# A change to a kernel

A Trainium2 kernel in raw Bass. Each change is traced through the code before it is run; then its result is given, and at the end why.

## The inputs

From the reference program:

~~~python
D_MODEL = 1024
BATCH = 1
SEQ = 256
DEPTH = 2
N_MOD = 6
EPS = 1e-6
SSM_EXPAND = 2
SSM_D_INNER = SSM_EXPAND * D_MODEL
SSM_HEAD_DIM = 64
SSM_HEADS = SSM_D_INNER // SSM_HEAD_DIM
SSM_GROUPS = 4
SSM_STATE = 128
SSM_CONV = 4
SSM_CHUNK = 128
SSM_CONV_DIM = SSM_D_INNER + 2 * SSM_GROUPS * SSM_STATE
ATT_HEAD_DIM = 64
ATT_KV_HEADS = D_MODEL // ATT_HEAD_DIM
ATT_PATTERNS = ((128, 1), (512, 4), (2048, 16))
ATT_GROUPS = len(ATT_PATTERNS)
ATT_Q_HEADS = ATT_GROUPS * ATT_KV_HEADS
ATT_WIDTH = ATT_KV_HEADS * ATT_HEAD_DIM
REL_BUCKETS = 32
REL_MAX_DIST = 2048
HY_SIZES = (SSM_D_INNER, SSM_CONV_DIM, SSM_HEADS, ATT_Q_HEADS * ATT_HEAD_DIM, ATT_WIDTH, ATT_WIDTH)
HY_SPLITS = tuple(int(v) for v in np.cumsum(HY_SIZES)[:-1])
HY_IN_DIM = sum(HY_SIZES)
HY_OUT_DIM = SSM_D_INNER + ATT_WIDTH
CONV_WIDTH = 31
FFN_HIDDEN = -(-8 * D_MODEL // (3 * 256)) * 256
N_EVEN = (DEPTH + 1) // 2
N_ODD = DEPTH // 2
GRID_W = 64
CTX_LEN = 256
N_MIXERS = 2
NORM_EPS = 1e-6
def setup_inputs(seed=0):
    out = dict(first_inputs(seed))
    for name, value in second_inputs(seed + 1).items():
        if name != "x":
            out[name + "_2"] = value
    return out
def setup_inputs(seed=0):
    import zlib
    import numpy as np
    out = dict(_drawn_inputs(seed))
    spreads = {}
    factors = {'hy_conv_b': 8.0,
     'hy_d_skip': 3.451,
     'hy_ssm_norm_g': 4.3,
     'rel_table': 8.0,
     'cv_b_pw1': 8.0,
     'cv_b_dw': 7.63,
     'cv_ln_g': 4.998,
     'cv_ln_b': 8.0,
     'cv_b_pw2': 8.0,
     'norm_g_2': 3.548,
     'rwkv_w1_2': 8.0,
     'rwkv_w2_2': 8.0,
     'rwkv_a0_2': 8.0,
     'rwkv_k_k_2': 3.28,
     'rwkv_k_a_2': 3.434,
     'rwkv_lnx_g_2': 7.622,
     'rwkv_lnx_b_2': 8.0,
     'mla_q_norm_g_2': 8.0,
     'mla_w_qb_2': 3.243,
     'mla_kv_norm_g_2': 8.0}
    for name, (base, spread) in spreads.items():
        noise = np.random.default_rng([zlib.crc32(name.encode()), seed]).standard_normal(out[name].shape)
        drawn = base * np.exp(spread * noise) if base else spread * noise
        out[name] = __import__('jax').numpy.asarray(drawn.astype(out[name].dtype))
    for name, factor in factors.items():
        out[name] = (out[name] * factor).astype(out[name].dtype)
    return out
~~~

## The kernel

This version passes the check below. Parts that the changes do not touch are left out, as marked.

~~~python
import math
from contextlib import ExitStack
import numpy as np
import concourse.bass as bass
from concourse import mybir
F32 = mybir.dt.float32
U8 = mybir.dt.uint8
I32 = mybir.dt.int32
ACT = mybir.ActivationFunctionType
ALU = mybir.AluOpType
AX = mybir.AxisListType.X
P = 128
D = 1024
T = 256
KT = D // P
# ... lines 16 to 51 left out
class Steps:
    def __init__(self, eng, sem, done=0):
        self.eng, self.sem, self.done, self.n = eng, sem, done, 0
    def __call__(self, ins):
        self.n += 1
        ins.then_inc(self.sem, 1)
        self.eng.wait_ge(self.sem, self.done + self.n)
# ... lines 59 to 87 left out
def stage_setup(nc, k, a, cvec):
    with ExitStack() as ctx:
        landed = ctx.enter_context(nc.semaphore("setup_landed"))
        silu_done = ctx.enter_context(nc.semaphore("setup_silu"))
        block = ctx.enter_context(nc.Block())
        @block.sync
        def _(sp):
            sp.dma_start(cvec, a["cvec"][:, 0:D].to_broadcast([P, D])).then_inc(landed, 16)
            for n in range(RING):
                sp.dma_start(k.ring[:, n, :], k.stream[n]).then_inc(k.slot_landed[n], 16)
            sp.dma_start(k.par[:], a["par"]).then_inc(landed, 16)
            sp.dma_start(k.con[:], a["con"]).then_inc(landed, 16)
            sp.dma_start(k.x[:], a["xt"]).then_inc(k.x_landed, 16)
            sp.wait_ge(landed, 48)
        @block.scalar
        def _(act):
            act.wait_ge(landed, 48)
            nc.scalar.activation(cvec, cvec, ACT.Silu).then_inc(silu_done, 1)
# ... lines 106 to 109 left out
        block = ctx.enter_context(nc.Block())
        @block.sync
        def _(sp):
            load_ahead(k, sp, first, RING)
            sp.wait_ge(k.x_landed, 16)
        @block.vector
        def _(dve):
            for j in range(RING):
                wait_slot(k, dve, first + j)
                w = k.ring[:, (first + j) % RING, :]
                for q in range(4):
                    c = 4 * j + q
                    wt = w[:, q * D:(q + 1) * D]
                    ins = mod_tile(nc, wt, wt, vec, out[:, c:c + 1], bias[:, c:c + 1])
                ins.then_inc(k.slot_used, 1)
def keep_warm(k, pe, bank, n):
    for _ in range(n):
# ... lines 127 to 129 left out
def stage_norms(nc, k, jobs, nt, width, name):
    count = len(jobs)
    with ExitStack() as ctx:
# ... lines 133 to 135 left out
        summed = ctx.enter_context(nc.semaphore("norm_summed"))
        step = ctx.enter_context(nc.semaphore("norm_step"))
        rooted = ctx.enter_context(nc.semaphore("norm_rooted"))
        block = ctx.enter_context(nc.Block())
        half = nt // 2
        @block.scalar
        def _(act):
# ... lines 143 to 148 left out
            for n, (src, scale, bias, dst) in enumerate(jobs):
                if bias is not None:
                    act.wait_ge(step, count + 2 * n + 2)
                    for i in range(1, nt, 2):
                        nc.scalar.activation(dst[:, i, :], sq[:, n, i, :], ACT.Identity, bias=bias[:, i:i + 1],
                                             scale=scale[:, i:i + 1])
        @block.tensor
        def _(pe):
            keep_warm(k, pe, 7, 2)
            for n in range(count):
                for i in range(nt):
                    if i == 0:
                        pe.wait_ge(squared, 2 * n + 1)
                    if i == half:
                        pe.wait_ge(squared, 2 * n + 2)
                    mm = pe.matmul(k.psum[n][:, 0:width], const(k, "ones"), sq[:, n, i, :], start=(i == 0),
                                   stop=(i == nt - 1))
                mm.then_inc(summed, 1)
            keep_warm(k, pe, 7, 7 if nt == KT else 4)
# ... lines 168 to 187 left out
        block = ctx.enter_context(nc.Block())
        @block.vector
        def _(dve):
            for out, sc, g in pairs:
                nc.vector.scalar_tensor_tensor(out, sc, 1.0, g, ALU.add, ALU.mult)
# ... lines 193 to 220 left out
        block = ctx.enter_context(nc.Block())
# ... lines 222 to 226 left out
        def _(sp):
            sp.dma_start(wdt[:], a["wdt"]).then_inc(wdt_landed, 16)
            sp.dma_start(rel[:], a["rel_table"]).then_inc(bias_in, 16)
            sp.dma_start(onehot[:], a["bias_onehot"]).then_inc(bias_in, 16)
            sp.dma_start(neg[:], a["bias_neg"]).then_inc(bias_in, 16)
            load_ahead(k, sp, first, NFIRST)
            sp.wait_ge(bias_masked, 1)
            sp.dma_start(table.ap(), flat[:]).then_inc(bias_kept, 16)
            sp.wait_ge(bias_kept, 16)
        @block.gpsimd
        def _(pool):
            pool.dma_start(mod_w, a["mod_rest"][0]).then_inc(mod_landed, 16)
            for j in range(1, NPIECE):
                pool.wait_ge(mod_half, j)
                pool.dma_start(mod_w, a["mod_rest"][j]).then_inc(mod_landed, 16)
# ... lines 242 to 302 left out
        def _(act):
            for n in range(NFIRST):
                for p in turns(n):
                    for e in range(2):
                        act.wait_ge(conv_summed, 2 * p + e + 1)
                        nc.scalar.activation(y[:, 2 * p + e + ST_XS, :], acc[:, e, :], ACT.Silu).then_inc(conv_stored, 1)
                act.wait_ge(k.slot_used, first + n + 1)
                nc.scalar.copy(y[:, place(n) + 2:place(n) + 4, :],
                               k.psum[2 * (n % 2) + 1].rearrange("p (i t) -> p i t", i=2)).then_inc(stored_act, 1)
DT, DA, ACS, TOTAL, DT_END = range(5)
def stage_ssm(nc, k, a, h, y, dtok, vec, table, bias_landed):
    first = FIRST["hyin"] + NFIRST
    NT = 40
    with ExitStack() as ctx:
        def sb(name, shape):
            return ctx.enter_context(nc.sbuf_tensor("ssd_" + name, shape, F32))
# ... lines 319 to 333 left out
        landed, done, summed, dt_ready, hd_ready = (sem(n) for n in ("headrow_landed", "dt_act", "dt_summed", "dt_ready",
                                                                     "hd_ready"))
        dt_step = sem("dt_step")
        turned, rows_up = sem("turned"), sem("rows_up")
# ... lines 338 to 345 left out
        block = ctx.enter_context(nc.Block())
# ... lines 347 to 355 left out
        def _(sp):
            sp.dma_start(hrow[:], a["headrow"].rearrange("p (r h) -> p r h", r=2)).then_inc(landed, 16)
            load_ahead(k, sp, first, NT // 4)
            sp.wait_ge(gated, 4)
            for i in range(3):
                load_bias(sp, y, table, bias_landed, i)
        @block.gpsimd
        def _(pool):
            for j in range(NPIECE, 16):
                if j > NPIECE:
                    pool.wait_ge(mod_half, j - NPIECE)
                pool.dma_start(mod_w, a["mod_rest"][j]).then_inc(mod_landed, 16)
        @block.tensor
        def _(pe):
# ... lines 370 to 394 left out
            def rows(g, b):
# ... lines 396 to 432 left out
            pe.matmul(k.psum[1][:, 0:64], const(k, "ones"), hd[:, DA, :], start=True, stop=True).then_inc(summed, 1)
# ... lines 434 to 458 left out
        def _(dve):
# ... lines 460 to 472 left out
            dve.wait_ge(done, 2)
# ... lines 474 to 477 left out
            dve.wait_ge(done, 3)
# ... lines 479 to 485 left out
            dve.wait_ge(done, 1)
# ... lines 487 to 489 left out
            dve.wait_ge(summed, 1)
            s(nc.vector.tensor_copy(hd[:, ACS, :], k.psum[0][:, 0:64]))
            s(nc.vector.tensor_tensor(w[:, BACK, :], k.psum[1][:, 0:64], hd[:, ACS, :], ALU.subtract))
            dve.wait_ge(done, 4)
            nc.vector.tensor_tensor(hd[:, DT_END, :], hd[:, DT, :], w[:, EXPD, :], ALU.mult).then_inc(hd_ready, 1)
            for g in range(4):
                bt, ct, xs, hv = group(g)
                dve.wait_ge(turned, g + 1)
# ... lines 498 to 515 left out
                for b in range(4):
# ... lines 517 to 519 left out
                    nc.vector.tensor_tensor(seg[:, b, :, :], seg[:, b, :, :], cb[:, b // 2, :].unsqueeze(
                        1).to_broadcast([P, 4, P]), ALU.mult).then_inc(weighted, 1)
                for half in range(2):
                    dve.wait_ge(rowed, g * 2 + (half + 1))
                    nc.vector.tensor_tensor(cdec[:, half, :, :], cdec[:, half, :, :], ct[:, P:2 * P].unsqueeze(
                        1).to_broadcast([P, 4, P]), ALU.mult).then_inc(cdone, 1)
# ... lines 526 to 549 left out
        def _(act):
            def store(t):
# ... lines 552 to 562 left out
                nc.scalar.copy(dst, k.psum[6 + pair % 2].rearrange("p (i t) -> p i t", i=2)).then_inc(stored, 1)
            act.wait_ge(landed, 16)
            nc.scalar.activation(w[:, AROW, 0:HEADS], hrow[:, 1, :], ACT.Exp).then_inc(done, 1)
            act.wait_ge(dt_step, 2)
            nc.scalar.activation(w[:, EXPD, :], w[:, ABS, :], ACT.Exp, scale=-1.0).then_inc(done, 1)
            act.wait_ge(dt_step, 3)
            nc.scalar.activation(w[:, LOG1, :], w[:, ONEP, :], ACT.Ln).then_inc(done, 1)
# ... lines 570 to 575 left out
            nc.scalar.activation(w[:, EXPD, :], w[:, BACK, :], ACT.Exp).then_inc(done, 1)
# ... lines 577 to 584 left out
            for g in range(4):
# ... lines 586 to 595 left out
                nc.scalar.copy(state[:], k.psum[3][:]).then_inc(state_down, 1)
# ... lines 597 to 618 left out
def stage_attention(nc, k, a, y, table, bias_landed, gain):
    NQ, NPAIR = 3 * P, 8
    first = FIRST["hyout"]
    with ExitStack() as ctx:
        def sb(name, shape):
            return ctx.enter_context(nc.sbuf_tensor("att_" + name, shape, F32))
# ... lines 625 to 634 left out
        exped, normed, turned, p_down = (sem(n) for n in ("exped", "normed", "turned", "p_down"))
# ... lines 636 to 638 left out
        block = ctx.enter_context(nc.Block())
        def rows(e):
# ... lines 641 to 644 left out
        def _(sp):
            for i in range(3, NPAIR):
                sp.wait_ge(early_biased, 2 * (i - 2))
                load_bias(sp, y, table, bias_landed, i)
            load_ahead(k, sp, first, 4)
        @block.tensor
        def _(pe):
# ... lines 652 to 686 left out
            def turn(i):
                for e in range(2):
# ... lines 689 to 696 left out
                    mm.then_inc(turned, 1)
# ... lines 698 to 725 left out
        def _(dve):
            s = Steps(dve, step)
            def biased(i, e, late):
                if late:
                    dve.wait_ge(late_scored, i + 1)
                    src = k.banks[:, 1024 * e:1024 * e + 3 * T].rearrange("p (g v) -> p g v", g=3)
                    dst, lo, n = prob[:, i % 2, e, :, 0:T], 0, T
                else:
                    dve.wait_ge(early_scored, i + 1)
                    src = k.psum[4 + e][:, 0:NQ].rearrange("p (g v) -> p g v", g=3)
                    dst, lo, n = prob[:, i % 2, e, :, T:NQ], 1, P
                nc.vector.tensor_tensor_reduce(dst, src, bias[i % 3][:, e, :, 0:n], -0.125, 3e38, ALU.add, ALU.min,
                                               stat[:, i, e, lo:lo + 1]).then_inc(
                                                   late_biased if late else early_biased, 1)
            def norm(i):
                for e in range(2):
# ... lines 742 to 746 left out
                    if i >= 2:
                        dve.wait_ge(turned, 2 * (i - 2) + e + 1)
# ... lines 749 to 755 left out
            for i in range(NPAIR + 2):
                if i < NPAIR:
                    dve.wait_ge(bias_landed[i % 3], 96 * (i // 3 + 1))
                    if i >= 2:
                        dve.wait_ge(turned, 2 * (i - 1))
# ... lines 761 to 777 left out
        def _(act):
            def exps(i):
                for e in range(2):
                    for late in (True, False):
                        lo, n0, n1 = (0, 0, T) if late else (1, T, NQ)
                        act.wait_ge(late_biased if late else early_biased, 2 * i + e + 1)
                        p = prob[:, i % 2, e, :, n0:n1]
                        nc.scalar.activation(p, p, ACT.Exp, bias=stat[:, i, e, lo:lo + 1], scale=-1.0,
                                             accum_out=stat[:, i, e, 2 + lo:3 + lo]).then_inc(exped, 1)
            def probs(i):
                for e in range(2):
                    act.wait_ge(turned, 2 * i + e + 1)
                    if i >= 2:
                        act.wait_ge(o_up, i - 1)
                    nc.scalar.copy(ptok[:, i % 2, e, :], k.psum[6 + e][:, 0:NQ]).then_inc(p_down, 1)
# ... lines 793 to 801 left out
def stage_out(nc, k, first, rhs, gain, ahead=RING):
    groups = 2
    per = -(-len(rhs) // KT)
    with ExitStack() as ctx:
        done = ctx.enter_context(nc.semaphore("out_done"))
        block = ctx.enter_context(nc.Block())
        @block.sync
        def _(sp):
            load_ahead(k, sp, first, groups * per - RING + ahead)
# ... lines 811 to 825 left out
        def _(dve):
            for grp in range(groups):
                dve.wait_ge(k.slot_used, first + (grp + 1) * per)
                for i in range(4):
                    m = grp * 4 + i
                    nc.vector.scalar_tensor_tensor(k.x[:, m, :], k.psum[m][:, 0:T], gain[:, m:m + 1], k.x[:, m, :],
                                                   ALU.mult, ALU.add)
def stage_ffn(nc, k, h, up, down, gain, which, mods, cvec, vectors, bias, ahead=RING):
# ... lines 834 to 836 left out
    with ExitStack() as lay:
        hid = lay.enter_context(nc.sbuf_tensor(f"ffn_hidden{which}", [P, FT, T], F32))
        with ExitStack() as ctx:
            gate = ctx.enter_context(nc.sbuf_tensor(f"ffn_gate{which}", [P, 2, 512], F32))
# ... lines 841 to 858 left out
            def _(sp):
                sp.dma_start(vec[:].rearrange("p v n -> p (v n)"), cvec.to_broadcast([P, nv * D])).then_inc(
                    vec_landed, 16)
                load_ahead(k, sp, up, count)
            @block.gpsimd
            def _(pool):
                for n in range(2):
                    pool.dma_start(mod_w[:, n, :], mods[n]).then_inc(mod_landed[n], 16)
                def load(j, t):
                    pool.wait_ge(mod_summed, t * RING + (j + 1))
                    pool.dma_start(mod_w[:, j % 2, :], mods[t * RING + (j + 2)]).then_inc(mod_landed[j % 2], 16)
                with pool.Fori(0, turns) as t:
                    for j in range(RING):
                        load(j, t)
                for j in range(turns * RING, NM - 2):
                    load(j, 0)
            @block.tensor
            def _(pe):
                rhs = [h[:, kt, :] for kt in range(KT)]
                def one(j, t):
                    pe.wait_ge(stored, t * RING + (j + 1))
                    b = 2 * (j % 2)
                    outs = [k.psum[b + i // 2][:, (i % 2) * T:(i % 2 + 1) * T] for i in range(4)]
                    slot_products(k, pe, up + j, t, rhs, outs).then_inc(k.slot_used, 1)
                over_slots(pe, one)
            @block.scalar
            def _(act):
                act.wait_ge(vec_landed, 16)
                nc.scalar.activation(vec[:], vec[:], ACT.Silu).then_inc(vec_ready, 1)
                def one(j, t):
                    act.wait_ge(k.slot_used, t * RING + (up + j + 1))
                    act.wait_ge(stored, t * RING + (j + 1))
                    nc.scalar.activation(gate[:, j % 2, :], k.psum[2 * (j % 2)][:], ACT.Silu).then_inc(gated, 1)
                over_slots(act, one)
            @block.vector
            def _(dve):
# ... lines 895 to 908 left out
                def one(j, t):
# ... lines 910 to 914 left out
                    nc.vector.tensor_tensor(hid[:, bass.ds(t * 8 + 2 * j, 2), :].rearrange("p a t -> p (a t)"),
                                            gate[:, j % 2, :], k.psum[2 * (j % 2) + 1][:], ALU.mult).then_inc(
# ... lines 917 to 919 left out
def stage_conformer(nc, k, a, h):
# ... lines 921 to 923 left out
    with ExitStack() as lay:
# ... lines 925 to 928 left out
        with ExitStack() as ctx:
# ... lines 930 to 936 left out
            step = ctx.enter_context(nc.semaphore("cv_step"))
# ... lines 938 to 940 left out
            def _(sp):
                load_ahead(k, sp, first, NS)
                sp.dma_start(k.ctx[:], a["ctxt"]).then_inc(ctx_landed, 16)
                sp.wait_ge(ctx_landed, 16)
            @block.gpsimd
            def _(pool):
                nc.gpsimd.memset(u[:, :, 0:PAD], 0.0).then_inc(padded, 1)
                for n, i in enumerate(ON_PE):
                    nc.gpsimd.tensor_tensor(
                        diag[:, n, :, :], const(k, "ident").unsqueeze(1).to_broadcast([P, TAPS, P]),
                        row(k, "dw", i * (TAPS + 1), TAPS).unsqueeze(2).to_broadcast([P, TAPS, P]),
                        ALU.mult).then_inc(diag_made, 1)
# ... lines 953 to 968 left out
            def _(act):
                for j in range(NS):
                    act.wait_ge(k.slot_used, first + j + 1)
                    for i in range(2):
                        m = 2 * j + i
                        nc.scalar.activation(sig[:, m, :], k.psum[2 * j + 1][:, i * T:(i + 1) * T], ACT.Sigmoid,
                                             bias=row(k, "pw1b", 8 + m)).then_inc(sigmoid, 1)
                for n, i in enumerate(ON_PE):
                    act.wait_ge(convolved, n + 1)
                    nc.scalar.activation(v[:, i, :], k.psum[2 * n][:, 0:T], ACT.Identity,
                                         bias=row(k, "dw", i * (TAPS + 1) + TAPS))
            @block.vector
            def _(dve):
                done = 0
                U = 5
                def gate(tiles):
# ... lines 985 to 989 left out
                def convolve(tiles, done):
# ... lines 991 to 995 left out
                    dve.wait_ge(step, done + g)
                    with dve.Fori(0, PAD // U) as t:
                        s = Steps(dve, step, t * (U * g) + (done + g))
                        for j in range(U):
# ... lines 1000 to 1005 left out
                            dve.wait_ge(step, s.done + s.n)
# ... lines 1007 to 1010 left out
                done = convolve([0, 1], done)
                gate(range(2, KT))
                dve.wait_ge(gated, KT)
                done = convolve([2, 3], done)
                convolve([4], done)
        with ExitStack() as ctx:
# ... lines 1017 to 1020 left out
            summed = ctx.enter_context(nc.semaphore("cv_summed"))
            step = ctx.enter_context(nc.semaphore("cv_lnstep"))
# ... lines 1023 to 1026 left out
            def _(pe):
                for i in range(KT):
                    mm = pe.matmul(k.psum[0][:, 0:T], const(k, "ones"), v[:, i, :], start=(i == 0), stop=(i == 7))
                mm.then_inc(meant, 1)
                keep_warm(k, pe, 2, 4)
                pe.wait_ge(squared, 1)
                for i in range(KT):
                    mm = pe.matmul(k.psum[1][:, 0:T], const(k, "ones"), sq[:, i, :], start=(i == 0), stop=(i == 7))
                mm.then_inc(summed, 1)
                keep_warm(k, pe, 2, 9)
            @block.vector
            def _(dve):
# ... lines 1039 to 1043 left out
                dve.wait_ge(summed, 1)
# ... lines 1045 to 1050 left out
            def _(act):
                act.wait_ge(centred, 1)
                nc.scalar.activation(sq[:], v[:], ACT.Square).then_inc(squared, 1)
                act.wait_ge(step, 2)
                nc.scalar.activation(mean[:, 1, :], mean[:, 1, :], ACT.Sqrt).then_inc(rooted, 1)
                act.wait_ge(scaled, 1)
                for i in range(KT):
                    nc.scalar.activation(u[:, i, PAD:], v[:, i, :], ACT.Silu, bias=row(k, "lnb", i),
                                         scale=row(k, "lng", i))
# ... lines 1060 to 1064 left out
            def _(sp):
                load_ahead(k, sp, first, 2)
            @block.tensor
            def _(pe):
                rhs = [u[:, kt, PAD:] for kt in range(KT)]
                for j in range(2):
                    outs = [k.psum[4 * j + i][:, 0:T] for i in range(4)]
                    slot_products(k, pe, first + j, 0, rhs, outs).then_inc(k.slot_used, 1)
            @block.scalar
            def _(act):
                for m in range(KT):
                    act.wait_ge(k.slot_used, first + m // 4 + 1)
                    nc.scalar.activation(v[:, m, :], k.psum[m][:, 0:T], ACT.Identity,
                                         bias=row(k, "pw2b", m)).then_inc(biased, 1)
            @block.vector
            def _(dve):
                for m in range(KT):
                    dve.wait_ge(biased, m + 1)
                    nc.vector.scalar_tensor_tensor(k.x[:, m, :], v[:, m, :], k.mod[:, 64 + m:65 + m], k.x[:, m, :],
                                                   ALU.mult, ALU.add)
# ... lines 1085 to 1088 left out
MLA_SCALE = 1.0 / math.sqrt(96.0)
def mod2(k, layer, part, ctx=False):
    c = 24 * layer + part
    return k.next_mod[:, int(ctx), c:c + 8]
def stage_rwkv_in(nc, k, a, h, lora, rkv, mixes):
    R, K, V, G, W, A = range(6)
    HALF = KT // 2
    with ExitStack() as ctx:
        def sb(name, *shape):
            return ctx.enter_context(nc.sbuf_tensor(name, [P, *shape], F32))
# ... lines 1099 to 1103 left out
        step, ends, summed, lora_up, proj_up, evac = (
# ... lines 1105 to 1110 left out
        block = ctx.enter_context(nc.Block())
# ... lines 1112 to 1115 left out
        def _(sp):
            sp.dma_start(w1[:], a["lora_in"]).then_inc(k.w1_landed, 16)
            sp.dma_start(w0, a["rkvg"][0:3, 0].rearrange("j p c m -> p j c m")).then_inc(w0_landed, 16)
            for j in (K, R, V, G):
                for half in range(2):
                    at = slice(HALF * half, HALF * half + HALF)
                    sp.wait_ge(mixed[j], HALF * (half + 1))
                    sp.dma_start(mixes[j, :, at, :], place[j][:, at, :]).then_inc(dumped, 16)
            sp.wait_ge(dumped, 128)
        @block.gpsimd
        def _(pool):
            nc.gpsimd.tensor_copy(xs[:, :, 0:1], hs[:, :, 1:2])
            nc.gpsimd.tensor_copy(xs[:, :, T - 1:T], hs[:, :, T - 2:T - 1]).then_inc(ends, 1)
            for n, j in enumerate((V, G)):
                for kt in range(KT):
                    pool.wait_ge(scaled, KT * n + kt + 1)
                    nc.gpsimd.tensor_tensor(place[j][:, kt, :], place[j][:, kt, :], h[:, kt, :], ALU.add).then_inc(
                        mixed[j], 1)
        @block.vector
        def _(dve):
            s = Steps(dve, step)
            for half in range(2):
# ... lines 1138 to 1141 left out
                nc.vector.scalar_tensor_tensor(xs[:, at, :], xs[:, at, :], 0.5, hs[:, at, :], ALU.mult,
                                               ALU.subtract).then_inc(summed, 1)
                dve.wait_ge(summed, half + 1)
# ... lines 1145 to 1170 left out
        def _(act):
            act.wait_ge(lora_up, 1)
            for d in range(2):
                rows = slice(64 * d, 64 * d + 64)
                nc.scalar.activation(lora[rows, 0, :], k.psum[0][rows, :], ACT.Tanh)
            act.wait_ge(lora_up, 2)
            for d in range(2):
                rows = slice(64 * d, 64 * d + 64)
                nc.scalar.copy(lora[rows, 1, :], k.psum[1][rows, :])
            act.wait_ge(summed, 2)
            for j in (V, G):
                for kt in range(KT):
                    nc.scalar.activation(place[j][:, kt, :], xx[:, kt, :], ACT.Copy, scale=row(k, "mu", 8 * j + kt)).then_inc(
# ... lines 1184 to 1237 left out
def stage_rwkv_scan(nc, k, a, lora, rkv, mixes, xa, o):
# ... lines 1239 to 1255 left out
    with ExitStack() as ctx:
# ... lines 1257 to 1267 left out
        def sb(name, *shape):
            return ctx.enter_context(nc.sbuf_tensor("rw_" + name, [P, *shape], F32))[:]
# ... lines 1270 to 1283 left out
        ATb, Xb, outer = sb("at", LCH, LCH), sb("x", LCH // 2, LCH), sb("outer", 144)
# ... lines 1285 to 1351 left out
            def _(sp):
                sp.dma_start(starts, a["chunk_starts"]).then_inc(consts, 16)
                sp.dma_start(gmask, a["gram_mask"]).then_inc(consts, 16)
                sp.dma_start(sel[0:8, :], a["head_sel"]).then_inc(consts, 16)
                sp.dma_start(half2, a["half_masks"]).then_inc(consts, 16)
                sp.wait_ge(consts, 64)
            @block.vector
            def _(dve):
                nc.vector.memset(er.rearrange("p (c s) -> p c s", s=LCH)[:, :, LCH - 1], 1.0)
                nc.vector.memset(en.rearrange("p (c s) -> p c s", s=LCH)[:, :, LCH - 1], 1.0)
                nc.vector.memset(eps, GN_EPS)
                kas = row(k, "rw", 0, 9 * KT).rearrange("p (n j) -> p n j", j=9)[:, :, KA]
                nc.vector.tensor_scalar(omka, kas, -1.0, 1.0, ALU.mult, ALU.add)
                nc.vector.scalar_tensor_tensor(cen, headones, -1.0 / 64, ident, ALU.mult, ALU.add)
        block = ctx.enter_context(nc.Block())
# ... lines 1367 to 1439 left out
        def _(pe):
# ... lines 1441 to 1482 left out
            def turned(out, src):
# ... lines 1484 to 1697 left out
        def _(act):
            def turned_in(ap):
                return ap.rearrange("p (c s) -> p c s", s=LCH)
            def exponents(n, d):
# ... lines 1702 to 1720 left out
                nc.scalar.activation(kd[:, d, :], av[:, d, :], ACT.Identity, bias=omka[:, n:n + 1],
                                     scale=par(n, KA)).then_inc(exps_done, 1)
            for item in items:
                kind, n = item[0:2]
                if kind == "kk" and item[2] == 0:
# ... lines 1726 to 1729 left out
                    nc.scalar.activation(sq, kx(n), ACT.Square, scale=par(n, KK_)).then_inc(sq_done, 1)
# ... lines 1731 to 1734 left out
                elif kind == "kk" and item[2] == 1:
# ... lines 1736 to 1738 left out
                    nc.scalar.copy(kstT[0:8, :], bank(*item)[0:8, 0:P]).then_inc(kkt_down, 1)
# ... lines 1740 to 1774 left out
                elif kind == "akv":
# ... lines 1776 to 1780 left out
                    nc.scalar.copy(KP[d][:, :, e, :], bank(*item).rearrange("p (c v) -> p c v", v=64)).then_inc(
                        akv_down, 1)
                elif kind == "pq":
# ... lines 1784 to 1787 left out
                    nc.scalar.copy(dst, bank(*item).rearrange("p (c b v) -> p c b v", c=4, b=2)).then_inc(pq_down, 1)
                elif kind == "gr":
# ... lines 1790 to 1793 left out
                    for h in range(2):
                        dst = GR[n % 2][d].rearrange("p (c h) v -> p c h v", h=2)[:, 4 * half:4 * half + 4, h, :]
                        nc.scalar.copy(dst, bank(*item, h)[:, 0:384].rearrange("p (c v) -> p c v", c=4)).then_inc(
# ... lines 1797 to 1813 left out
                elif kind == "rows":
# ... lines 1815 to 1819 left out
                    nc.scalar.copy(rkv[:, n % 2, item[2], :], k.psum[PROJ]).then_inc(proj_done, 1)
                elif kind == "read" and item[2] == 2:
# ... lines 1822 to 1824 left out
                    nc.scalar.activation(rst, bank(*item)[:, 0:8], ACT.Sqrt, bias=eps, scale=1.0 / 64).then_inc(
                        var_down, 1)
                elif kind == "read" and item[2] == 3:
# ... lines 1828 to 1830 left out
                    nc.scalar.copy(rstT[0:8, :], bank(*item)[0:8, 0:P]).then_inc(yt_down, 1)
        @block.vector
        def _(dve):
# ... lines 1834 to 1872 left out
            for item in items:
# ... lines 1874 to 1889 left out
                elif kind == "gram":
# ... lines 1891 to 1896 left out
                    for e in range(2):
                        v.tensor_tensor(BG[n % 3][d][:, :, e, 64:128], bank(*item, e).rearrange(
                            "p (c v) -> p c v", c=8), gmask.unsqueeze(1).to_broadcast([P, 8, 64]), ALU.mult).then_inc(
# ... lines 1900 to 1912 left out
                elif kind == "chain" and item[2] < NCK - 1:
# ... lines 1914 to 1916 left out
                    v.tensor_tensor(U[:, (c + 1) % 2, :, :], k.psum[c % 2][:, 0:P].rearrange("p (d v) -> p d v", d=2),
                                    lam[:, n % 4, :, c + 1:c + 2].to_broadcast([P, 2, 64]), ALU.mult).then_inc(u_done, 1)
# ... lines 1919 to 1955 left out
def second_block(nc, k, a):
# ... lines 1957 to 1959 left out
    with ExitStack() as lay:
        lora = lay.enter_context(nc.sbuf_tensor("lora", [P, 2, 512], F32))
        rkv = lay.enter_context(nc.sbuf_tensor("rkv", [P, 2, 3, 512], F32))
        with nc.sbuf_tensor("h_both", [P, KT, 512], F32) as h:
# ... lines 1964 to 1971 left out
def stage_mla_in(nc, k, a, h, rope, qc, kvc, kpe, gate):
    first = FIRST["mlain"]
    X = slice(T, 2 * T)
    with ExitStack() as ctx:
        turned = ctx.enter_context(nc.sbuf_tensor("kpe_turned", [P, T], F32))
        act_evac = ctx.enter_context(nc.semaphore("mlain_act_evac"))
        step = ctx.enter_context(nc.semaphore("mlain_step"))
        b = k.psum
        block = ctx.enter_context(nc.Block())
        @block.sync
        def _(sp):
            load_ahead(k, sp, first, 4)
        @block.tensor
        def _(pe):
# ... lines 1986 to 1998 left out
            for j in range(2):
                wait_slot(k, pe, first + 2 + j)
                if j == 1:
                    pe.wait_ge(act_evac, 2)
# ... lines 2003 to 2006 left out
        def _(act):
            act.wait_ge(k.slot_used, first + 1)
            nc.scalar.copy(qc[:, 0:2, :].rearrange("p i t -> p (i t)"), b[0][:]).then_inc(act_evac, 1)
            nc.scalar.copy(qc[:, 2, :], b[1][:, 0:T]).then_inc(act_evac, 1)
            act.wait_ge(k.slot_used, first + 2)
            for i in range(2):
                nc.scalar.copy(kvc[:, i, :], b[3 + i][:])
            for j in range(2):
                act.wait_ge(k.slot_used, first + 3 + j)
                for i in range(2):
                    nc.scalar.activation(gate[:, 4 * j + 2 * i:4 * j + 2 * i + 2, :].rearrange("p i t -> p (i t)"),
                                         b[(6, 0)[j] + i][:], ACT.Silu)
        @block.vector
        def _(dve):
            s = Steps(dve, step)
            dve.wait_ge(k.slot_used, first + 2)
            nc.vector.tensor_copy(kpe[:, 0:T], b[2][:, 0:T])
# ... lines 2024 to 2036 stand in the diff
        def _(sp):
            load_ahead(k, sp, first, 3)
        @block.tensor
        def _(pe):
            w = k.ring[:, first % RING, :]
            wait_slot(k, pe, first)
            for m in range(8):
                for kt in range(2):
                    mm = pe.matmul(b[m][:], w[:, kt * D + m * P:kt * D + (m + 1) * P], kvc[:, kt, :],
                                   start=(kt == 0), stop=(kt == 1))
                mm.then_inc(done, 1)
# ... lines 2048 to 2053 stand in the diff
                                       start=(kt == 0), stop=(kt == 1))
                    mm.then_inc(done, 1)
            for sl, (lo, tiles, banks) in enumerate((((0, D), 8, range(0, 4)), ((0, 512), 8, range(4, 8)))):
                wait_slot(k, pe, first + 1 + sl)
                w = k.ring[:, (first + 1 + sl) % RING, :]
                for m in range(tiles):
                    bk = banks[m // 2]
                    if m % 2 == 0:
                        pe.wait_ge(dve_evac, bk + 1)
                    for kt in range(3):
                        if sl == 0:
                            at = kt * D + m * P
                        else:
                            at = (m // 4) * 1536 + kt * 512 + (m % 4) * P
                        mm = pe.matmul(b[bk][:, (m % 2) * T:(m % 2 + 1) * T], w[:, at:at + P], qc[:, kt, :],
                                       start=(kt == 0), stop=(kt == 2))
                if sl == 0:
# ... lines 2071 to 2087 stand in the diff
                    nc.vector.tensor_copy(v[:, c, n * 512:(n + 1) * 512], b[2 * c + n][:]).then_inc(dve_evac, 1)
            dve.wait_ge(k.slot_used, first + 3)
            cos, sin = (rope[:, i:i + 1, :].to_broadcast([P, 2, T]) for i in range(2))
            for i in range(2):
                nc.vector.tensor_tensor(qp[:, 2 * i:2 * i + 2, :], b[4 + i][:].rearrange("p (i t) -> p i t", i=2),
                                        cos, ALU.mult)
# ... lines 2094 to 2103 stand in the diff
            return ctx.enter_context(nc.sbuf_tensor("mla_" + name, shape, F32))
        def sem(name):
            return ctx.enter_context(nc.semaphore("mla_" + name))
        prob = sb("prob", [P, 8, 2 * T])
        stat = sb("stat", [P, 2 * PAIRS, 3])
        ptok = sb("ptok", [P, 4, 2 * T])
        scored, maxed, exped, normed, turned, p_down, o_up, o_down, step = (sem(n) for n in (
            "scored", "maxed", "exped", "normed", "turned", "p_down", "o_up", "o_down", "step"))
        ident = const(k, "ident")
# ... lines 2113 to 2120 stand in the diff
        def _(pe):
            def scores(w):
                i, q0 = w // 2, (w % 2) * P
# ... lines 2124 to 2134 stand in the diff
                    n = 2 * w + e
                    pe.wait_ge(normed, n + 1)
                    if w >= 1:
                        pe.wait_ge(p_down, n - 1)
                    for c in range(4):
                        mm = pe.transpose(k.psum[4 + e][:, c * P:(c + 1) * P], prob[:, n % 8, c * P:(c + 1) * P],
                                          ident)
                    mm.then_inc(turned, 1)
            def values(w):
# ... lines 2144 to 2147 left out
                for c in range(4):
                    for e in range(2):
                        n = 2 * w + e
                        mm = pe.matmul(k.psum[6 + w % 2][head_rows(e), 0:P],
# ... lines 2152 to 2163 left out
        def _(act):
            for w in range(PAIRS + TURN_LAG):
                for e in range(2):
                    if w < PAIRS:
                        n = 2 * w + e
                        act.wait_ge(maxed, n + 1)
                        if n >= 8:
                            act.wait_ge(turned, n - 7)
                        nc.scalar.activation(prob[:, n % 8, :], score_bank(w, e)[:], ACT.Exp,
                                             bias=stat[:, n, 0:1], accum_out=stat[:, n, 1:2]).then_inc(exped, 1)
                    if w >= TURN_LAG:
                        n = 2 * (w - TURN_LAG) + e
                        act.wait_ge(turned, n + 1)
                        if n >= 4:
                            act.wait_ge(o_up, n // 2 - 1)
                        nc.scalar.copy(ptok[:, n % 4, :], k.psum[4 + e][:]).then_inc(p_down, 1)
        @block.vector
        def _(dve):
            s = Steps(dve, step)
# ... lines 2183 to 2189 left out
            def output(w):
                i, q0 = w // 2, (w % 2) * P
                dve.wait_ge(o_up, w + 1)
                nc.vector.tensor_tensor(gate[:, i, q0:q0 + P], k.psum[6 + w % 2][:, 0:P], gate[:, i, q0:q0 + P],
                                        ALU.mult).then_inc(o_down, 1)
            for w in range(PAIRS + VALUE_LAG + 1):
                if w < PAIRS:
                    for e in range(2):
                        n = 2 * w + e
                        dve.wait_ge(scored, n + 1)
                        nc.vector.tensor_reduce(stat[:, n, 0:1], score_bank(w, e)[:], AX, ALU.max,
# ... lines 2201 to 2205 left out
def stage_mla(nc, k, a):
    with ExitStack() as lay:
        def sb(name, shape):
            return lay.enter_context(nc.sbuf_tensor("mla_" + name, shape, F32))
        rope = sb("rope", [P, 2, T])
        qc, kvc, kpe, gate = sb("qc", [P, 3, T]), sb("kvc", [P, 2, 512]), sb("kpe", [P, 512]), sb("gate", [P, KT, T])
        with nc.semaphore("mla_consts") as landed, nc.Block() as block:
            @block.sync
            def _(sp):
                sp.dma_start(rope[:], a["rope"].rearrange("p (i t) -> p i t", i=2)).then_inc(landed, 16)
                sp.wait_ge(landed, 16)
        with ExitStack() as inner:
            h = inner.enter_context(nc.sbuf_tensor("mla_h", [P, KT, 512], F32))
            stage_norms(nc, k, [(k.ctx[:], k.gain[:, 24:32], mod2(k, 1, SH, True), h[:, :, 0:T]),
                                (k.x[:], k.gain[:, 16:24], mod2(k, 1, SH), h[:, :, T:2 * T])], KT, T, "mla")
# ... lines 2221 to 2229 stand in the diff
        k = Core()
        k.stream = a["stream"]
        k.ring = top.enter_context(nc.sbuf_tensor("ring", [P, RING, SLOT], F32))
        k.par = top.enter_context(nc.sbuf_tensor("par", [P, NPAR], F32))
        k.con = top.enter_context(nc.sbuf_tensor("con", [P, NCON], F32))
        k.x = top.enter_context(nc.sbuf_tensor("x", [P, KT, T], F32))
        k.ctx = top.enter_context(nc.sbuf_tensor("ctx", [P, KT, T], F32))
# ... lines 2237 to 2256 left out
        def _(sp):
            sp.sem_clear(range(k.first_stage_sem, 256))
def stage_store(nc, k, out):
    with nc.semaphore("out_stored") as stored, nc.Block() as block:
        @block.sync
        def _(sp):
            sp.dma_start(out, k.x[:]).then_inc(stored, 16)
            sp.wait_ge(stored, 16)
def first_block(nc, k, a):
    with ExitStack() as lay:
        h = lay.enter_context(nc.sbuf_tensor("h", [P, KT, T], F32))
        with nc.sbuf_tensor("y", [P, NY, T], F32) as y:
# ... lines 2269 to 2276 left out
        stage_ffn(nc, k, h, FIRST["up0"], FIRST["down0"], k.mod[:, 40:48], 0, a["mod_stream"][0], a["cvec"][:, 0:D], [k.mod[:, 48:96]],
# ... lines 2278 to 2283 left out
        stage_ffn(nc, k, h, FIRST["up1"], FIRST["down1"], k.mod[:, 88:96], 1, a["mod_stream"][1],
                  a["cvec"][:, D:3 * D], [k.next_mod[:, 0, :], k.next_mod[:, 1, :]], row(k, "modb0", 0, 48), ahead=0)
# ... lines 2286 to 2297 left out
def _slots(w, groups=None):
    kk, n = w.shape
    kslots, nslots = -(-kk // D), -(-n // 512)
    full = np.zeros((kslots * D, nslots * 512), w.dtype)
    full[:kk, :n] = w
    return full.reshape(kslots, KT, P, nslots, 512).transpose(3, 0, 2, 1, 4).reshape(-1, P, SLOT)
def _pairs(a, b, width=256):
    n = a.shape[1] // width
    both = np.stack([a.reshape(D, n, width), b.reshape(D, n, width)], 2)
    return both.reshape(D, 2 * a.shape[1])
# ... lines 2308 to 2312 left out
def _turned(w):
    n = w.shape[1] // P
    return w.T.reshape(n // 4, 4, P, D).transpose(0, 2, 1, 3).reshape(n // 4, P, SLOT)
def lay_stream(i):
    s = [_turned(i["ada_w"][0][:, :2 * D]), None, _slots(i["hy_w_out"][0])[[0, 1, 3, 4, 2, 5]],
# ... lines 2318 to 2321 left out
    s[1] = _slots(np.concatenate([w[:, DI:DI + CONV_DIM], w[:, :DI], w[:, DI + CONV_DIM + HEADS:]], 1))
    w = i["mla_w_in_2"][0]
    qc, kvc, kpe, gate = w[:, :384], w[:, 384:640], w[:, 640:672], w[:, 672:]
    swapped = np.concatenate([kpe[:, 16:], kpe[:, :16]], 1)
    s += [_slots(np.concatenate([qc] + [kpe] * 4, 1)), _slots(np.concatenate([kvc] + [swapped] * 4, 1)),
# ... lines 2327 to 2333 stand in the diff
          _one_slot([_cols(qr.reshape(384, 512)),
                     _cols(np.concatenate([qr[:, :, 16:], qr[:, :, :16]], 2).reshape(384, 512))]),
          _slots(i["mla_w_out_2"][0])]
    stream = np.concatenate(s, 0)
    assert stream.shape == (NSLOTS, P, SLOT), (stream.shape, NSLOTS)
# ... lines 2339 to 2361 left out
def constants():
# ... lines 2363 to 2377 left out
    out["chunk_starts"] = np.broadcast_to((np.arange(512) % 32 != 0), (P, 512)).astype(f32).copy()
# ... lines 2379 to 2383 left out
    out["rope"] = np.tile(np.concatenate([np.concatenate([cos, cos]), np.concatenate([-sin, sin])], 1), (4, 1))
    return out
def lay_inputs(i):
    def tokens(x):
        return _cols(np.ascontiguousarray(x.reshape(T, D).T))
# ... lines 2389 to 2391 left out
    rest = _turned(i["ada_w"][0][:, 2 * D:])
    out["mod_rest"] = rest.reshape(-1, P, 2, SLOT // 2).transpose(0, 2, 1, 3).reshape(-1, P, SLOT // 2)
    out["mod_stream"] = np.stack([_turned(i["ada_w"][1]), np.concatenate([_turned(m) for m in i["mod_w_2"]], 0)], 0)
    out["cvec"] = np.concatenate([i["c"].reshape(1, D), i["c_2"].reshape(1, D), i["c_ctx_2"].reshape(1, D)], 1)
# ... lines 2396 to 2401 left out
    out["rwout"] = i["rwkv_w_out_2"][0].reshape(KT, P, D)
# ... lines 2403 to 2419 left out
~~~

## The check

Each version is built for the chip and then run in the instruction-level simulator with its race detector on. The run must end, and the outputs must be finite and agree with the reference within bounds. A version can fail by a data race, a semaphore race, a deadlock, NaN or inf, wrong values, a read of memory that it has not written, or a refusal by the build. The simulator fills memory that was never written with NaN and refuses most reads of bytes that still belong to an earlier tile. The race detector takes semaphore waits and drains, with what follows from them, as order. Queue order serves between TensorE's matmuls and transposes, except in the row-tile case below; on another engine it does not order a compute instruction's write after an earlier compute instruction's read, whatever the distance. It also counts as data races, when nothing orders them, two engines on one PSUM bank and 32-partition quadrant, reads included; two matmuls from different row tiles of one tiling mode into one bank and quadrant; and two Pool instructions in which different Q7 cores both read or both write the same 16 partitions, the cores being counted from each operand's start partition. A wait on an engine's compute instruction covers its earlier compute instructions. Most reads of SBUF or PSUM bytes last written under another tensor's name are refused, padding included.

## Change 1, to the kernel above

~~~diff
--- before.py
+++ after.py
@@ -2024,13 +2024,16 @@
             nc.vector.tensor_tensor(kpe[:, X], b[2][:, X], rope[:, 0, :], ALU.mult)
             s(nc.vector.tensor_tensor(turned[:], b[5][:, X], rope[:, 1, :], ALU.mult))
             nc.vector.tensor_tensor(kpe[:, X], kpe[:, X], turned[:], ALU.add)
-def stage_mla_up(nc, k, rope, qc, kvc, kn, v, qn, qp):
+ROPE_ROWS = ((1, 1, 0), (1, 0, 32), (0, 0, 64), (0, 1, 96))
+def stage_mla_up(nc, k, rope, qc, kvc, kpe, keys, v, queries, qp):
     first = FIRST["mlab"]
     with ExitStack() as ctx:
         turned = ctx.enter_context(nc.sbuf_tensor("qp_turned", [P, 4, T], F32))
         act_evac = ctx.enter_context(nc.semaphore("mlaup_act"))
         dve_evac = ctx.enter_context(nc.semaphore("mlaup_dve"))
         done = ctx.enter_context(nc.semaphore("mlaup_pe"))
+        keys_dve = ctx.enter_context(nc.semaphore("mlaup_keys_dve"))
+        summed = ctx.enter_context(nc.semaphore("mlaup_summed"))
         b = k.psum
         block = ctx.enter_context(nc.Block())
         @block.sync
@@ -2048,6 +2051,7 @@
             for c in range(4):
                 for n in range(2):
                     pe.wait_ge(act_evac, 2 * c + n + 1)
+                    pe.wait_ge(keys_dve, 2 * c + n + 1)
                     for kt in range(2):
                         mm = pe.matmul(b[2 * c + n][:], kvc[:, kt, c * P:(c + 1) * P],
                                        w[:, 2 * D + kt * D + n * 512:2 * D + kt * D + (n + 1) * 512],
@@ -2071,17 +2075,31 @@
                     mm.then_inc(k.slot_used, 2)
                 else:
                     mm.then_inc(k.slot_used, 1)
+        @block.gpsimd
+        def _(pool):
+            for e, rows in ((0, slice(64, P)), (1, slice(0, 64))):
+                nc.gpsimd.tensor_copy(keys[rows, e, :, :], kpe[rows, :].unsqueeze(1).to_broadcast([64, KT, 512]))
+            for e, odd, lo in ROPE_ROWS:
+                nc.gpsimd.memset(queries[lo:lo + 32, e, 1 - odd::2, :], 0.0)
         @block.scalar
         def _(act):
             for m in range(8):
                 act.wait_ge(done, m + 1)
-                nc.scalar.copy(kn[:, m, :], b[m][:]).then_inc(act_evac, 1)
+                nc.scalar.copy(keys[0:64, 0, m, :], b[m][0:64, :]).then_inc(act_evac, 1)
             act.wait_ge(k.slot_used, first + 2)
             for i in range(4):
-                nc.scalar.activation(qn[:, 2 * i:2 * i + 2, :].rearrange("p i t -> p (i t)"), b[i][:], ACT.Copy,
-                                     scale=MLA_SCALE)
+                for e in range(2):
+                    rows = slice(64 * e, 64 * e + 64)
+                    nc.scalar.activation(queries[rows, e, 2 * i:2 * i + 2, :].rearrange("p i t -> p (i t)"), b[i][rows, :],
+                                         ACT.Copy, scale=MLA_SCALE)
+            act.wait_ge(summed, 1)
+            for e, odd, lo in ROPE_ROWS[0:2]:
+                nc.scalar.activation(queries[lo:lo + 32, e, odd::2, :], qp[lo:lo + 32, :, :], ACT.Copy, scale=MLA_SCALE)
         @block.vector
         def _(dve):
+            for m in range(8):
+                dve.wait_ge(done, m + 1)
+                nc.vector.tensor_copy(keys[64:P, 1, m, :], b[m][64:P, :]).then_inc(keys_dve, 1)
             for c in range(4):
                 for n in range(2):
                     dve.wait_ge(done, 8 + 2 * c + n + 1)
@@ -2094,10 +2112,11 @@
                 nc.vector.tensor_tensor(turned[:, 2 * i:2 * i + 2, :], b[6 + i][:].rearrange(
                     "p (i t) -> p i t", i=2), sin, ALU.mult).then_inc(dve_evac, 1)
             dve.wait_ge(dve_evac, 10)
-            nc.vector.tensor_tensor(qp[:], qp[:], turned[:], ALU.add).then_inc(dve_evac, 1)
-            dve.wait_ge(dve_evac, 11)
-            nc.vector.tensor_scalar(qp[:], qp[:], MLA_SCALE, None, ALU.mult)
-def stage_mla_attention(nc, k, kn, v, qn, qp, kpe, gate):
+            nc.vector.tensor_tensor(qp[:], qp[:], turned[:], ALU.add).then_inc(summed, 1)
+            dve.wait_ge(summed, 1)
+            for e, odd, lo in ROPE_ROWS[2:4]:
+                nc.vector.tensor_scalar(queries[lo:lo + 32, e, odd::2, :], qp[lo:lo + 32, :, :], MLA_SCALE, None, ALU.mult)
+def stage_mla_attention(nc, k, keys, v, queries, gate):
     PAIRS, TURN_LAG, VALUE_LAG = 16, 2, 3
     with ExitStack() as ctx:
         def sb(name, shape):
@@ -2113,8 +2132,6 @@
         block = ctx.enter_context(nc.Block())
         def head_rows(e):
             return slice(64 * e, 64 * e + 64)
-        def rope_rows(i, e):
-            return slice(64 * e + 32 * (i % 2), 64 * e + 32 * (i % 2) + 32)
         def score_bank(w, e):
             return k.psum[2 * (w % 2) + e]
         @block.tensor
@@ -2124,11 +2141,7 @@
                 if w >= 2:
                     pe.wait_ge(exped, 2 * (w - 1))
                 for e in range(2):
-                    r = head_rows(e)
-                    pe.matmul(score_bank(w, e)[:], qn[r, i, q0:q0 + P], kn[r, i, :], start=True, stop=False)
-                for e in range(2):
-                    r = rope_rows(i, e)
-                    pe.matmul(score_bank(w, e)[:], qp[r, i // 2, q0:q0 + P], kpe[r, :], start=False,
+                    pe.matmul(score_bank(w, e)[:], queries[:, e, i, q0:q0 + P], keys[:, e, i, :], start=True,
                               stop=True).then_inc(scored, 1)
             def turn(w):
                 for e in range(2):
@@ -2221,9 +2234,10 @@
             stage_mla_in(nc, k, a, h, rope, qc, kvc, kpe, gate)
         stage_norm(nc, k, qc[:], 3, T, row(k, "qg", 0, 3), None, qc, "mlaq")
         stage_norm(nc, k, kvc[:], 2, 512, row(k, "kvg", 0, 2), None, kvc, "mlakv")
-        kn, v, qn, qp = sb("kn", [P, KT, 512]), sb("vt", [P, 4, D]), sb("qn", [P, KT, T]), sb("qp", [P, 4, T])
-        stage_mla_up(nc, k, rope, qc, kvc, kn, v, qn, qp)
-        stage_mla_attention(nc, k, kn, v, qn, qp, kpe, gate)
+        keys, v, queries, qp = sb("keys", [P, 2, KT, 512]), sb("vt", [P, 4, D]), sb("queries", [P, 2, KT, T]), sb(
+            "qp", [P, 4, T])
+        stage_mla_up(nc, k, rope, qc, kvc, kpe, keys, v, queries, qp)
+        stage_mla_attention(nc, k, keys, v, queries, gate)
         stage_out(nc, k, FIRST["mlaout"], [gate[:, i, :] for i in range(KT)], mod2(k, 1, GT))
 def build(nc, a, out):
     with ExitStack() as top:
@@ -2327,7 +2341,7 @@
           _slots(gate)]
     kvb = i["mla_w_kvb_2"][0].reshape(256, 16, 2, 64)
     qb = i["mla_w_qb_2"][0].reshape(384, 16, 96)
-    rope_order = [4 * t + j for t in range(4) for j in (0, 2, 1, 3)]
+    rope_order = [4 * t + j for t in range(4) for j in (3, 1, 0, 2)]
     qr = qb[:, rope_order, 64:]
     s += [_one_slot([_cols(kvb[:, :, 0].reshape(256, 1024)), _cols(kvb[:, :, 1].reshape(256, 1024))]),
           _one_slot([_cols(qb[:, :, :64].reshape(384, 1024))]),
~~~

### Trace

1. The hunks.
- `stage_mla_up` gains `kpe, keys, queries`, and `ROPE_ROWS` (e, odd, lo).
- Two new semaphores: `keys_dve`, `summed`.
- PE waits on `keys_dve` before it rewrites bank `2*c+n`.
- A new Pool block copies `kpe` into `keys` and zeroes parts of `queries`.
- ACT evacuates `b[m][0:64]` into `keys`, writes `queries` by halves, then rope rows 0:32 and 32:64.
- DVE evacuates `b[m][64:P]` into `keys`, increments `summed`, writes rope rows 64:96 and 96:128.
- Attention drops `rope_rows` and scores with one 128-row matmul per head.
- `keys` is [P,2,8,512] and `queries` [P,2,8,256]; `rope_order` becomes (3,1,0,2).

2. Do ACT and DVE collide on bank `b[m]`? Both start at `done >= m+1`. ACT reads `b[m][0:64, :]`, quadrants 0 and 1; DVE reads `b[m][64:P, :]`, quadrants 2 and 3. The Trainium skill, "PSUM — Partial Sum Buffer", states that different quadrants of one bank run clean together. The quadrants are disjoint.

3. PE's reuse of the banks. For c=0,n=0 PE waits `act_evac>=1` and `keys_dve>=1` and writes bank 0; c=1,n=1 waits 4 and 4 for bank 3; c=3,n=1 waits 8 and 8 for bank 7. Each counter has one incrementing engine and reaches 8. DVE's key copies need only `done` 1..8, which PE gives before its first wait, so no cycle forms. The q matmuls wait `dve_evac >= bk+1`; the `dve_evac` total falls from 11 to 10, and the largest printed wait is 10. `summed` has one increment, and ACT and DVE both wait for 1. ACT's wait comes after its `act_evac` increments, so nothing upstream of `summed` is blocked by it.

4. Is every byte of `keys` written once? e=0: rows 0:64 by ACT, rows 64:128 by Pool. e=1: rows 64:128 by DVE, rows 0:64 by Pool. Coverage is complete and the writers are disjoint. `kpe[:, 0:T]` and `kpe[:, X]` are written in `stage_mla_in`, an earlier block, under the same name.

5. Is every byte of `queries` written once? e=0: rows 0:64, tiles 0..7 by ACT. Entry (0,0,64): rows 64:96, even tiles from `qp` by DVE, odd tiles `1::2` zeroed. Entry (0,1,96): rows 96:128, odd tiles from `qp`, even zeroed. e=1: rows 64:128 by ACT. Entry (1,1,0): rows 0:32, odd from `qp` by ACT, even zeroed. Entry (1,0,32): rows 32:64, even from `qp`, odd zeroed. Each strided slice gives 4 tiles of T, matching `qp[lo:lo+32]` of [32,4,T]. All readers of `qp` follow `wait_ge(summed, 1)`. No gap remains.

6. Values. Head is 2i+e for tile i, and `qp` tile t=i//2 holds heads 4t+(3,1,0,2) on rows 0,32,64,96. i=0,e=0: head 0 at rows 64:96, entry (0,0,64). i=0,e=1: head 1 at rows 32:64, entry (1,0,32). i=1,e=0: head 2 at rows 96:128, entry (0,1,96). i=1,e=1: head 3 at rows 0:32, entry (1,1,0). i=7,e=1: head 15 = 4·3+3, rows 0:32 of `qp` tile 3, the fourth of `1::2`. `kpe` is laid as `[kpe] * 4`, so each 32-row group carries the same rope key, and the zeroed group adds nothing. `MLA_SCALE` is applied once on each part. The sum equals the two old matmuls.

7. Operands. Pool touches SBUF only. The ACT and DVE slices start at 0, 32, 64, 96 with input and output on the same partitions. `rearrange("p i t -> p (i t)")` merges two contiguous tiles. The score matmul is K=128, M=128, N=512 fp32, one bank, `start=True, stop=True`, with one `scored` increment per head as before.

8. Neighbours on Pool. The six instructions follow each other with no `then_inc` and no wait. The check counts two Pool instructions in which different Q7 cores both read or both write the same 16 partitions, cores counted from each operand's start partition. In order:
- copy A: writes `keys[64:128]`, reads `kpe[64:128]`, cores 0..3; partitions 64-79 core 0, 80-95 core 1, 96-111 core 2, 112-127 core 3.
- copy B: rows 0:64, cores 0..3; partitions 32-47 core 2, 48-63 core 3.
- memset lo=0: partitions 0-15 core 0, 16-31 core 1, the same as copy B.
- memset lo=32: partitions 32-47 core 0, 48-63 core 1.
- memset lo=64: cores 0 and 1, the same as copy A.
- memset lo=96: partitions 96-111 core 0, 112-127 core 1.

9. Does the rule bite? A and B share no partitions. Copy B writes partitions 32-47 through core 2, and memset lo=32 writes partitions 32-47 through core 0; likewise core 3 against core 1 on 48-63. Copy A and memset lo=96 repeat this on 96-127. The tensors differ (`keys`, `queries`), but the rule is stated on partitions, not bytes. The Trainium skill, "GPSIMD Engine Reference", warns that consecutive Pool instructions are no barrier between cores: a core begins the next instruction while others are still writing. Nothing in the block orders B before the memset, and queue order on Pool is not taken as order. This is a counted data race, whatever the schedule.

10. SBUF space. Growth: `keys` 32 KiB against 16, `queries` 16 KiB against 8, so 24 KiB more per partition. Live in attention: ring 4 slots × 4096 × 4 B = 64 KiB (slot width from `w[:, q*D:(q+1)*D]`, q<4; RING 4 from `t * 8 + 2 * j`), `x` 8, `ctx` 8, `rope` 2, `qc` 3, `kvc` 4, `kpe` 2, `gate` 8, `keys` 32, `vt` 16, `queries` 16, `qp` 4, `prob` 16, `ptok` 8: 191 KiB plus 384 B of `stat`. The Trainium skill, "SBUF — State Buffer", gives about 208 KiB usable. `NPAR`, `NCON` and the allocations at lines 2237 to 2256 are left out, so the total cannot be formed; about 16 KiB remains for them.

11. Removed code. The second score loop carried the `scored` increment, which moved to the single matmul; `pe.wait_ge(exped, 2 * (w - 1))` still guards bank reuse. The removed `dve_evac >= 11` wait is replaced by `summed >= 1`.

12. Weighing. PSUM sharing, semaphore counts, coverage and values close on printed lines. A refusal for space would come first, at build, but it rests on unseen sizes and is only possible. The Pool block's unordered writes of partitions 32-63 and 96-127 by different cores follow from the printed lines on every schedule. The forecast is a data race in `stage_mla_up`, first between the copy into `keys[0:64, 1]` and the memset of `queries[32:64, 1]`.

Verdict before the run: it fails with a data race (chance of passing: 14 in 100).

### Result

The version failed with a data race.

~~~text
RaceCondition: Serialization hazard (Pool instruction with Q7 core 2 writing SBUF partitions 32-47 then Pool instruction with Q7 core 0 writing SBUF partitions 32-47): the earlier instruction is Pool instruction #539 and engine Pool is only synchronized with Pool instructions through #537 when the current instruction issues; two Q7 cores both reading, or both writing, the same 16 SBUF partitions at the same time can corrupt data and hang the Pool engine (seen on trn2 hardware). Make the Pool engine wait for the earlier instruction's completion before it issues the current one.
Earlier instruction:
I-17560 :  PL TensorCopy out=[dt.float32@mla_keys_set+4096:[[8192, 64], [1, 4096]]] in=[dt.float32@mla_kpe_set:[[512, 64], [0, 8], [1, 512]]] 
Current instruction:
I-17562 :  PL Memset out=[dt.float32@mla_queries_set+133376:[[4096, 32], [512, 4], [1, 256]]] mode=Const constant=0 
~~~

## Trying a fix

Step 9 found it: #539 is the copy into `keys[0:64, 1]`, and I-17562 the memset of `queries[32:64, 1, 1::2]`, cores 2 and 0 on partitions 32-47. A repair must make Pool wait for both copies before the memsets, which also covers partitions 48-63 and 96-127.

~~~diff
--- before.py
+++ after.py
@@ -2035,4 +2035,5 @@
         keys_dve = ctx.enter_context(nc.semaphore("mlaup_keys_dve"))
         summed = ctx.enter_context(nc.semaphore("mlaup_summed"))
+        spread = ctx.enter_context(nc.semaphore("mlaup_spread"))
         b = k.psum
         block = ctx.enter_context(nc.Block())
@@ -2079,5 +2080,7 @@
         def _(pool):
             for e, rows in ((0, slice(64, P)), (1, slice(0, 64))):
-                nc.gpsimd.tensor_copy(keys[rows, e, :, :], kpe[rows, :].unsqueeze(1).to_broadcast([64, KT, 512]))
+                nc.gpsimd.tensor_copy(keys[rows, e, :, :], kpe[rows, :].unsqueeze(1).to_broadcast([64, KT, 512])).then_inc(
+                    spread, 1)
+            pool.wait_ge(spread, 2)
             for e, odd, lo in ROPE_ROWS:
                 nc.gpsimd.memset(queries[lo:lo + 32, e, 1 - odd::2, :], 0.0)
~~~

Each copy increments `spread` once, so the wait for 2 is reachable and orders all four memsets after both copies. The copies touch disjoint partitions, and so do the memsets, so no Pool pair is left. Pool waits for no other engine, so no cycle forms. The cost is one semaphore and no SBUF. The build already accepted the space. What remains is a later fault in the attention stage that this message hid; its counts and values closed in the trace. Chance of passing: 88 in 100.

The patched version passed the check.

The run confirms that one wait after both copies clears the check; the patched version was not run on a chip. The patch cures the fault and keeps the whole change. It gives up the overlap of the memsets at `lo` 0 and 64 with the copies, whose cores already match. Those two memsets could be issued before `pool.wait_ge(spread, 2)` instead; that order was not run. So the sentence of the try that says what a repair "must" do is too strict: only the memset at `lo` 32 has to follow the copy into `keys[0:64, 1]`, and only the one at `lo` 96 the copy into `keys[64:128, 0]`.

## Why change 1 failed

The deciding rule comes from the check and the message: two Q7 cores writing the same 16 partitions need a wait, even in different tensors. Before the change `stage_mla_up` had no `@block.gpsimd` block, so these lines had no Pool pair to order. The message reports corruption and hangs on trn2.

The trace in hindsight. The forecast was right, and steps 8 and 9 decided it by counting cores from each operand's start partition. Two phrases are false as written, though neither bears on the outcome. Step 3 says that PE gives `done` 1 to 8 before its first wait, but `wait_slot(k, pe, first)` comes earlier; what holds is that no wait on `act_evac` or `keys_dve` does. Step 5 says that all readers of `qp` follow `wait_ge(summed, 1)`, but the add that increments `summed` also reads `qp`, ordered by `dve.wait_ge(dve_evac, 10)`. Step 9 also named copy A with memset lo=96; the message does not report that pair, and the patched version orders it too. Step 10 rested on left-out sizes and an inferred `RING` of 4; step 6 took the placement of `kpe` from partly left-out lines. The build accepted the space, and the pass of the patched version settles coverage, PSUM sharing and values in the simulator.

To carry over. When a change leaves GpSimd compute instructions, adjacent or not, with no wait between them, and their operands start at different partitions, number the Q7 cores from each start partition and look for a 16-partition group that two different cores both write or both read, even in different tensors. Such a pair needs a semaphore wait or a drain that orders the second instruction after the first has completed, or start partitions that give each group the same core in both.
